# A change to a kernel

A Trainium2 kernel in raw Bass. Each change is traced through the code before it is run; then its result is given, and at the end why.

## The inputs

From the reference program:

~~~python
D_MODEL = 1024
BATCH = 1
SEQ = 256
DEPTH = 1
CHUNK = 64
MEM_LEN = 256
FOX_HEADS = 8
FOX_HEAD_DIM = 64
FOX_WIDTH = FOX_HEADS * FOX_HEAD_DIM
POOL_WIDTH = D_MODEL - FOX_WIDTH
POOL_WINDOWS = (2, 4, 8, 16)
POOL_GROUPS = len(POOL_WINDOWS)
POOL_GROUP_DIM = POOL_WIDTH // POOL_GROUPS
IN_COLS = 3 * FOX_WIDTH + POOL_WIDTH + FOX_HEADS
MEM_HEADS = 4
MEM_HEAD_DIM = 128
MEM_WIDTH = MEM_HEADS * MEM_HEAD_DIM
D_FF = ((-(-8 * D_MODEL // 3) + 255) // 256) * 256
Q_BLOCK = 128
EPS = 1e-6
DEPTH_2 = 2
N_A_LAYERS = DEPTH_2 // 2
N_B_LAYERS = DEPTH_2 - N_A_LAYERS
HEAD_DIM = 64
N_HEADS = D_MODEL // (2 * HEAD_DIM)
D_FF_2 = 2816
CONV_WIDTH = 3
NORM_EPS = 1e-6
_drawn_inputs = setup_inputs
def setup_inputs(seed=0):
    out = dict(first_inputs(seed))
    for name, value in second_inputs(seed + 1).items():
        if name != "x":
            out[name + "_2"] = value
    return out
def setup_inputs(seed=0):
    import zlib
    import numpy as np
    out = dict(_drawn_inputs(seed))
    spreads = {}
    factors = {'g_q_fox': 3.135,
     'g_k_fox': 3.151,
     'g_mem_q': 6.713,
     'g_mem_kv': 4.337,
     'g_q_mem': 6.553,
     'g_k_mem': 6.325,
     'g_ffn': 5.26,
     'kv_norm_g_2': 28.392,
     'attn_subln_g_2': 39.512,
     'norm_g_2': 6.601,
     'attn_lambda_2': 8.0}
    for name, (base, spread) in spreads.items():
        noise = np.random.default_rng([zlib.crc32(name.encode()), seed]).standard_normal(out[name].shape)
        drawn = base * np.exp(spread * noise) if base else spread * noise
        out[name] = __import__('jax').numpy.asarray(drawn.astype(out[name].dtype))
    for name, factor in factors.items():
        out[name] = (out[name] * factor).astype(out[name].dtype)
    return out
~~~

## The kernel

This version passes the check below. Parts that the changes do not touch are left out, as marked.

~~~python
import math
from contextlib import ExitStack
import numpy as np
import concourse.bass as bass
from concourse import mybir
F32 = mybir.dt.float32
F32R = mybir.dt.float32r
ALU = mybir.AluOpType
ACT = mybir.ActivationFunctionType
AX = mybir.AxisListType
P = 128
S = 256
TOKS = S // P
D = 1024
KD = D // P
HALF = 512
FOX_H, FOX_DH = 8, 64
MEM_H, MEM_DH = 4, 128
DIFF_H, DIFF_DH = 8, 64
# ... lines 20 to 28 left out
U_CIN, U_COUT = 86, 98
U_K, U_Q0, U_V0, U_Q1, U_V1, U_O = 168, 172, 174, 176, 178, 180
# ... lines 31 to 47 left out
ST = {n: i for i, n in enumerate(["h0", "mem", "h1", "h2", "h3", "y0", "h4", "y1", "h5", "y2", "h6", "y3",
# ... lines 49 to 55 left out
G_MIX, G_MEMKV, G_MEMQ, G_FFN, G_KV, G_POOL, G_SUB, G_QF, G_KF, G_QM, G_KM = (
# ... lines 57 to 61 left out
def build(nc, a, out):
    lambda_init = 0.8 - 0.6 * math.exp(-0.3)
    SUB_M = 1.0 / (1.0 - lambda_init) ** 2
    slopes = [2.0 ** (-8.0 * (h + 1) / DIFF_H) for h in range(DIFF_H)]
    ctx = ExitStack()
    with ctx:
        def sb(name, shape, dt=F32):
            return ctx.enter_context(nc.sbuf_tensor(name, shape, dt))
        def sem(name):
            return ctx.enter_context(nc.semaphore(name))
# ... lines 72 to 79 left out
        QT = sb("QT", [P, 8, S])
        KT = sb("KT", [P, 8, S])
        VD = sb("VD", [P, TOKS, D])
# ... lines 83 to 117 left out
        RS = sb("row_rstd", [P, len(ST), TOKS])
        HS = sb("head_squares", [P, 5, 16])
        HV = sb("head_var", [P, 5, 16])
        HR = sb("head_rstd", [P, 5, 16])
# ... lines 122 to 137 left out
        qz_g = [QT[:, :, :].rearrange("p (c m) t -> p m c t", m=2),
# ... lines 139 to 153 left out
        B = [ctx.enter_context(nc.psum_tensor(f"B{i}", [P, HALF], F32)) for i in range(6)]
        T = [ctx.enter_context(nc.psum_tensor(f"T{i}", [P, HALF], F32)) for i in range(2)]
        PAIR = [(B[0], B[1]), (B[2], B[3]), (B[4], B[5])]
# ... lines 157 to 170 left out
        w_hi, w_lo, w_used = sem("w_hi_written"), sem("w_lo_written"), sem("w_unit_used")
# ... lines 172 to 188 left out
        ssq, rstd = sem("row_squares_summed"), sem("row_rstd_ready")
# ... lines 190 to 201 left out
        ev_a, ev_d = sem("group_evacuated_tok0"), sem("group_evacuated_tok1")
        hn_sq, hn_sum, hn_r, hn_x = sem("head_squared"), sem("head_summed"), sem("head_rstd"), sem("head_normed")
        ht, ht_a, ht_d = sem("heads_turned"), sem("heads_T_bank0_out"), sem("heads_T_bank1_out")
# ... lines 205 to 212 left out
        at_s, at_x, at_e, at_r, at_c, at_v = (sem("scores_done"), sem("row_max_ready"),
                                                    sem("exp_done"), sem("probs_turned"), sem("probs_T_out"),
                                                    sem("values_done"))
        at_o, at_a = sem("attention_out"), sem("diff_probs_ready")
# ... lines 217 to 221 left out
        qz_ok = sem("query_halves_zeroed")
# ... lines 223 to 230 left out
        M_S, M_X, M_E, M_R = FOX_H, 2 * FOX_H, 2 * FOX_H, FOX_H
        D_S, D_X, D_E, D_R = M_S + MEM_H, M_X + MEM_H, M_E + 2 * MEM_H, M_R + MEM_H
        HT_QF, HT_KF, HT_KM, HT_QM, HT_KD, HT_QD = 0, 1, 2, 3, 4, 6
        FEED_U, FEED_B = (1, 2, 5, 6), (3, 4, 7, 8)
        EV_IN, EV_MEMKV, EV_CIN, EV_K, EV_Q0, EV_V0, EV_Q1, EV_V1 = 0, 4, 6, 12, 14, 15, 16, 17
# ... lines 236 to 240 left out
        def _(sp):
# ... lines 242 to 274 left out
            for n in range(4):
# ... lines 276 to 278 left out
                sp.dma_start(raw[n // 2][:, c:c + 2 * HALF].rearrange("p (k c) -> p k c", k=2),
                             w_in[:, 2 * n:2 * n + 2, 0:HALF]).then_inc(in_w0[n], 16)
# ... lines 281 to 306 left out
            for t in range(TOKS):
                for half in range(2):
                    sp.wait_ge(h_up, h_ready("out", t, half))
                    sp.dma_start(out[0, t * P:t * P + P, half * HALF:half * HALF + HALF],
                                 h[:, t, half * HALF:half * HALF + HALF]).then_inc(out_done, 16)
            sp.wait_ge(out_done, 64)
        @block.gpsimd
        def _(pool):
# ... lines 315 to 372 left out
            def row_stat(name):
                s = ST[name]
                for t in range(TOKS):
# ... lines 376 to 378 left out
                    pool.tensor_tensor(RS[:, s, t:t + 1], v, mhalf[:, 0:1], ALU.pow).then_inc(rstd, 1)
# ... lines 380 to 388 left out
            pool.wait_ge(ht, 2 * HT_KF + 2)
# ... lines 390 to 394 left out
            for t in range(TOKS):
                c = slice(t * MEM_H, t * MEM_H + MEM_H)
                pool.wait_ge(hn_sum, 3 + t + 1)
                link(pool.tensor_scalar(HV[:, 3, c], HS[:, 3, c], 1.0 / MEM_DH, EPS, ALU.mult, ALU.add))
                link(pool.tensor_tensor(HV[:, 3, c], HV[:, 3, c], mhalf[:, 0:MEM_H], ALU.pow))
                pool.tensor_tensor(HR[:, 3, c], HV[:, 3, c], RS[:, ST["h1"], t:t + 1].to_broadcast([P, MEM_H]),
                                   ALU.mult).then_inc(hn_r, 1)
# ... lines 402 to 407 left out
            for n, g in enumerate((2, 4)):
                pool.wait_ge(ev_a, EV_CIN + g + 1)
                pool.wait_ge(ev_d, EV_CIN + g + 1)
                pool.tensor_tensor(conv_places[g - 1], conv_places[g - 1], conv_places[g], ALU.mult).then_inc(conv_p, 1)
            row_stat("y1")
            post_gain(2, 0, 5)
# ... lines 414 to 434 stand in the diff
                pool.wait_ge(at_e, D_E + 8 * (p + 1))
                e = epsl[:, c].rearrange("p (t h) -> p t h", t=2)
                link(pool.tensor_tensor(e, l0, l0, ALU.mult))
                pool.tensor_scalar(epsl[:, c], epsl[:, c], SUB_M * EPS, 0.0, ALU.mult, ALU.add).then_inc(eps_l, 1)
                pool.wait_ge(hn_sum, HN_D + p + 1)
                pool.tensor_tensor(HR[:, 4, c], HV[:, 4, c], mhalf[:, 0:4], ALU.pow).then_inc(hn_r, 1)
# ... lines 441 to 445 left out
        def _(act):
            act.dma_start(ident[:, :], a["c_ident"]).then_inc(in_id, 16)
            act.dma_start(grow2[0:8, :], a["g_mix"][0].rearrange("(k c) -> k c", c=P)).then_inc(in_xgain, 16)
            def split(u, slot, n, to=None):
                act.wait_ge(w_loaded[slot], 32 * (n + 1) if slot == 2 else 32 * n)
                if to == RING:
                    act.wait_ge(w_used, u - RING)
                elif not (isinstance(u, int) and u < RING):
                    act.wait_ge(w_used, u - RING + 1)
                act.activation(whi[slot if to is None else to][:, :], raw[slot][:, :], ACT.Copy).then_inc(w_hi, 1)
# ... lines 456 to 459 left out
            def turned_hi(name, gain_cols, t, k0=0, k1=KD):
                for k in range(k0, min(k1, CHUNKS[name])):
# ... lines 462 to 464 left out
                    act.activation(xhi[:, k, t * P:t * P + P], turn_banks(name)[k // 2][:, (k % 2) * P:(k % 2) * P + P], ACT.Copy,
                                   scale=gains[:, g:g + 1]).then_inc(xt_hi, 1)
            def tok_squares(stat, src, t, waits):
                for half in range(2):
                    if waits:
                        act.wait_ge(*waits[half])
                    if ST[stat] or half or t:
                        act.wait_ge(ssq, 4 * ST[stat] + 2 * t + half)
                    act.activation(junk[:, :], src(t, half), ACT.Square, scale=math.sqrt(MEAN[stat] / D),
                                   accum_out=SS[:, ST[stat], t, half:half + 1]).then_inc(ssq, 1)
            def h_squares(stat, reader, t):
                waits = [(in_x[t], 16)] * 2 if reader == "x" else [(h_up, h_ready(reader, t, half)) for half in range(2)]
                tok_squares(stat, lambda t, half: h[:, t, half * HALF:half * HALF + HALF], t, waits)
# ... lines 478 to 491 left out
            def evac(e, u_last, dst, pair, stat):
                act.wait_ge(w_used, u_last + 1)
                act.wait_ge(rstd, 2 * ST[stat] + 1)
                act.activation(dst, pair[0][:, :], ACT.Copy, scale=RS[:, ST[stat], 0:1]).then_inc(ev_a, 1)
            def head_square(n, src, e):
                act.wait_ge(ev_a, e + 1)
                act.wait_ge(ev_d, e + 1)
# ... lines 499 to 501 left out
            def heads_out(n, dst, gain_col=None, scale=1.0, bank=T[0]):
                act.wait_ge(ht, 2 * n + 1)
                g = scale if gain_col is None else gains[:, gain_col:gain_col + 1]
                act.activation(dst, bank[:, :].rearrange("p (c t) -> p c t", c=2), ACT.Copy, scale=g)\
                    .then_inc(ht_a, 1)
            def mem_round_hi(r):
                t, k0 = r // 2, 4 * (r % 2)
                act.wait_ge(mem_t, r + 1)
                for j in range(4):
                    g = G_MEMKV + k0 + j
                    act.activation(yhi[:, k0 + j, t * P:t * P + P], T[1][:, j * P:j * P + P], ACT.Copy,
                                   scale=gains[:, g:g + 1]).then_inc(mem_hi, 1)
            def mem_squares(t):
                tok_squares("mem", lambda t, half: nat[:, t, half * HALF:half * HALF + HALF], t, [(in_mem[t], 16)] * 2)
            def fill_evac(g, dst, stat):
                act.wait_ge(fill_tok0, g + 1)
                act.wait_ge(rstd, 2 * ST[stat] + 1)
                act.activation(dst, FILL[0][:, :], ACT.Copy, scale=RS[:, ST[stat], 0:1]).then_inc(ev_a, 1)
            def fox_queries_out():
                act.wait_ge(ht, 2 * HT_QF + 1)
                act.wait_ge(qz_ok, 2)
                for m in range(2):
                    r = slice(m * FOX_DH, m * FOX_DH + FOX_DH)
                    ins = act.activation(qz_g[0][r, m, 0:2, :], T[0][r, :].rearrange("p (c t) -> p c t", c=2), ACT.Copy,
                                         scale=gains[r, G_QF:G_QF + 1])
                ins.then_inc(ht_a, 1)
            def probs_out(r0, i, cols, bank=None):
# ... lines 529 to 532 left out
                act.activation(pT[i % 2][:, 0:cols], src[:, 0:cols], ACT.Copy).then_inc(at_c, 1)
            def causal_exp(x0, i, src, sign=1.0):
                act.wait_ge(at_x, x0 + 2 * i + 2)
                for t, c0, c1 in ((0, 0, 128), (1, 128, 384)):
                    col = 2 * i + t
                    act.activation(probs[i % 4][:, c0:c1], src[:, c0:c1], ACT.Exp,
                                   bias=nmax[:, col:col + 1], scale=sign, accum_out=lsum[:, col:col + 1]).then_inc(at_e, 1)
# ... lines 540 to 544 left out
            act.activation(junk[:, 0:P], work[:, 0:P], ACT.Copy).then_inc(zero_ok, 1)
            act.wait_ge(zero_ok, 2)
            act.wait_ge(gain_ok, 2)
            for k in range(KD):
# ... lines 549 to 552 left out
                act.activation(whi[k // 4][:, c], raw[k // 4][:, c], ACT.Copy).then_inc(w0_hi, 1)
# ... lines 554 to 560 left out
            act.activation(wfhi[:, :, :], wf[:, :, :], ACT.Copy).then_inc(wf_hi_s, 1)
# ... lines 562 to 566 left out
            act.activation(fT[:, :], T[0][0:FOX_H, 0:S], ACT.Copy).then_inc(f_raw, 1)
            split_at(4, 5)
            act.wait_ge(f_out, 3)
            act.activation(fl[:, 2, :], fl[:, 1, :], ACT.Exp, scale=-1.0).then_inc(f_act, 1)
# ... lines 571 to 587 left out
            for i in range(FOX_H):
# ... lines 589 to 608 left out
                elif i == 6:
                    act.wait_ge(py_done, 1)
                    act.wait_ge(w_used, U_IN + 8)
                    for g in range(4):
                        act.activation(xhi[:, 4 + g, :], B[g // 2][:, g % 2 * S:g % 2 * S + S], ACT.Copy,
                                       scale=gains[:, G_POOL + g:G_POOL + g + 1]).then_inc(pool_hi, 1)
# ... lines 615 to 625 left out
            def query_squares(t):
# ... lines 627 to 629 left out
                act.activation(SQ[:, t * HALF:t * HALF + HALF], MQB[t][:, :], ACT.Square,
                               scale=RS[:, ST["h1"], t:t + 1]).then_inc(hn_sq, 1)
# ... lines 632 to 637 left out
            def mem_probs_out(t):
                if t:
                    act.wait_ge(at_v, FOX_H + 2)
                for g in range(2):
                    act.wait_ge(at_r, M_R + 2 * t + g + 1)
                    act.activation(pT[g][:, :], T[g][:, :], ACT.Copy).then_inc(at_c, 1)
# ... lines 644 to 654 left out
            act.wait_ge(ht, 2 * HT_QM + 1)
            act.activation(QT[:, 0:4, 0:P], T[0][:, :].rearrange("p (c t) -> p c t", c=4), ACT.Copy,
                           scale=gains[:, G_QM:G_QM + 1]).then_inc(ht_a, 1)
# ... lines 658 to 663 left out
            act.wait_ge(rstd, 2 * ST["mem"] + 1)
            act.activation(memV[:, 0, :], MVB[0][:, :], ACT.Copy, scale=RS[:, ST["mem"], 0:1]).then_inc(ev_a, 1)
# ... lines 666 to 678 left out
            def kv_round_hi(r):
                t, k0 = r // 2, 4 * (r % 2)
                act.wait_ge(kv_t, r + 1)
                for j in range(4):
                    g = G_KV + k0 + j
                    ins = act.activation(yhi[:, k0 + j, t * P:t * P + P], T[1][:, j * P:j * P + P], ACT.Copy,
                                         scale=gains[:, g:g + 1])
                ins.then_inc(kv_hi, 1)
            def ffn(f, stat, reader, gain, k0=0, kv=False):
# ... lines 688 to 691 left out
                def gate_of(j, u, pair):
                    act.wait_ge(w_used, u + 1)
                    if not (isinstance(j, int) and j == 0 and f == 0):
                        act.wait_ge(act_ok, 2 * (FJ * f + j))
                    for t in range(TOKS):
                        act.activation(gate[:, t, :], pair[t][:, 0:256], ACT.Silu,
                                       scale=RS[:, ST[stat], t:t + 1]).then_inc(gate_ok, 1)
                def act_out(j, hi=ahi[:, :]):
                    act.wait_ge(act_t, FJ * f + j + 1)
                    act.activation(hi, T[0][:, :], ACT.Copy).then_inc(act_hi, 1)
                split_at(u0 + 3)
                act.wait_ge(rstd, 2 * ST[stat] + 2)
# ... lines 704 to 732 left out
            def conv_u_out(p):
# ... lines 734 to 740 left out
                for k in (2 * p, 2 * p + 1):
                    ins = act.activation(convx[:, k, :], u[:, k % 2, :], ACT.Copy,
                                         scale=gains[:, G_CONV + 16 + k:G_CONV + 17 + k])
                ins.then_inc(conv_u, 1)
            def conv_hi(p):
                act.wait_ge(conv_x, p + 1)
                act.wait_ge(w_used, U_CIN + 11 if p < 2 else U_CIN + 12)
                act.activation(xhi[:, 2 * p:2 * p + 2, :], convx[:, 2 * p:2 * p + 2, :], ACT.Copy).then_inc(xt_hi, 2)
# ... lines 749 to 759 left out
            split_at(U_COUT, U_COUT + 1)
# ... lines 761 to 767 left out
            split_at(*range(U_COUT + 2, U_COUT + 6))
            sum_squares("y1", "ffn2", U_COUT + 3, (), n2(0, 4), early=8)
            ffn(2, "h5", "ffn2", n2(0, 4), k0=8)
            sum_squares("y2", "ffn3", U_FFN[2] + 32, (), n2(1, 0), early=8)
            ffn(3, "h6", "ffn3", n2(1, 0), 8, kv=True)
            sum_squares("y3", "q", U_FFN[3] + 32)
            def q_round_hi(j):
                act.wait_ge(q_t, j + 1)
                for c in range(2):
                    g = n2(1, 2) + 2 * j + c
                    ins = act.activation(xhi[:, 2 * j + c, :], T[j % 2][:, c * S:c * S + S], ACT.Copy,
                                         scale=gains[:, g:g + 1])
# ... lines 780 to 791 stand in the diff
                h_squares("h7", "q", t)
            evac(EV_K, U_K + 1, k_nat[0][:, 0, :], PAIR[2], "h6")
            q_round_hi(0)
            q_round_hi(1)
            split_at(U_Q0)
            q_round_hi(2)
            q_round_hi(3)
            split_at(U_Q0 + 1)
            evac(EV_K + 1, U_K + 3, k_nat[1][:, 0, :], PAIR[0], "h6")
            heads_out(HT_KD, KT[:, 0:2, :], bank=B[4])
            split_at(U_V0)
            heads_out(HT_KD + 1, KT[:, 4:6, :])
            split_at(U_V0 + 1)
            evac(EV_Q0, U_Q0 + 1, q_nat[0][:, 0, :], PAIR[1], "h7")
            split_at(U_Q1)
            queries_out(0, T[0])
            split_at(U_Q1 + 1)
            evac(EV_V0, U_V0 + 1, VD[:, 0, 0:HALF], PAIR[0], "h6")
            def o_squares(p):
                act.wait_ge(at_v, D_R + 2 * p + 2)
                if p >= 2:
                    act.wait_ge(hn_sum, HN_D + p - 1)
                act.activation(osq[:, p % 2, :], B[p][:, :], ACT.Square).then_inc(hn_sq, 1)
            def heads_hi(p):
                act.wait_ge(ao_t, p + 1)
                act.activation(xhi[:, 2 * p:2 * p + 2, :], T[1][:, :].rearrange("p (c t) -> p c t", c=2), ACT.Copy,
                               scale=gains[:, G_SUB:G_SUB + 1]).then_inc(ao_hi, 1)
            def diff_exp(m):
                if m >= 4:
                    act.wait_ge(at_r, D_R + m // 2 - 1)
                causal_exp(D_X, m, scores[m % 4], -1.0)
            diff_exp(0)
            diff_exp(1)
            split_at(U_V1)
# ... lines 826 to 828 left out
            split_at(U_V1 + 1)
            diff_exp(4)
            evac(EV_Q1, U_Q1 + 1, q_nat[1][:, 0, :], PAIR[1], "h7")
            probs_out(D_R, 1, 384, T[0])
            diff_exp(5)
            queries_out(1, T[1])
            diff_exp(6)
            probs_out(D_R, 2, 384, T[0])
            diff_exp(7)
# ... lines 838 to 852 stand in the diff
            diff_exp(13)
            split_at(U_O + 2)
            o_squares(2)
            diff_exp(14)
            diff_exp(15)
            probs_out(D_R, 6, 384, T[0])
            split_at(U_O + 3)
            probs_out(D_R, 7, 384, T[0])
            heads_hi(2)
            o_squares(3)
            split_at(U_O + 4)
            heads_hi(3)
# ... lines 865 to 869 left out
        def _(dve):
# ... lines 871 to 884 left out
            def turned_lo(name, gain_cols, t, k0=0, k1=KD):
                for k in range(k0, min(k1, CHUNKS[name])):
# ... lines 887 to 890 left out
                    dve.scalar_tensor_tensor(out=xlo[:, k, x], in0=turn_banks(name)[k // 2][:, (k % 2) * P:(k % 2) * P + P],
                                             scalar=gains[:, g:g + 1], in1=xhi[:, k, x].bitcast(F32),
                                             op0=ALU.mult, op1=ALU.subtract).then_inc(xt_lo, 1)
# ... lines 894 to 904 left out
            def evac(e, u_last, dst, pair, stat):
                dve.wait_ge(w_used, u_last + 1)
                dve.wait_ge(rstd, 2 * ST[stat] + 2)
                dve.tensor_scalar(dst, pair[1][:, :], RS[:, ST[stat], 1:2], None, ALU.mult).then_inc(ev_d, 1)
# ... lines 909 to 912 left out
            def head_scale(n, x, heads, dh):
                dve.wait_ge(hn_r, n + 1)
                v = x.rearrange("p t (h d) -> p t h d", d=dh)
                for t in range(TOKS):
                    r = HR[:, n, t * heads:(t + 1) * heads].unsqueeze(2).to_broadcast([P, heads, dh])
                    dve.tensor_tensor(v[:, t], v[:, t], r, ALU.mult).then_inc(hn_x, 1)
            def heads_out(n, dst, gain_col=None, scale=1.0, bank=T[1]):
                dve.wait_ge(ht, 2 * n + 2)
                g = scale if gain_col is None else gains[:, gain_col:gain_col + 1]
                dve.tensor_scalar(dst, bank[:, :].rearrange("p (c t) -> p c t", c=2), g, None, ALU.mult)\
                    .then_inc(ht_d, 1)
# ... lines 924 to 928 left out
            def post_update(b, stat, reader, t, pairs=PAIR):
# ... lines 930 to 933 left out
                for half in range(2):
                    c = slice(half * HALF, half * HALF + HALF)
                    dve.wait_ge(ssq, 4 * ST[stat] + 2 * t + half + 1)
                    ins = dve.tensor_tensor(tmp[:, half, :], pairs[half][t][:, :], gpost[:, c], ALU.mult)
                link(ins)
                dve.wait_ge(rstd, 2 * ST[stat] + t + 1)
                for half in range(2):
                    c = slice(half * HALF, half * HALF + HALF)
                    dve.scalar_tensor_tensor(out=h[:, t, c], in0=tmp[:, half, :], scalar=RS[:, ST[stat], t:t + 1],
                                             in1=h[:, t, c], op0=ALU.mult, op1=ALU.add).then_inc(h_up, 1)
# ... lines 944 to 947 left out
            dve.memset(qz_g[0][FOX_DH:P, 0], 0.0).then_inc(qz_ok, 1)
            dve.memset(qz_g[0][0:FOX_DH, 1], 0.0).then_inc(qz_ok, 1)
# ... lines 950 to 952 left out
            def mem_round_lo(r):
                t, k0 = r // 2, 4 * (r % 2)
                dve.wait_ge(mem_hi, 4 * r + 4)
                for j in range(4):
                    g, x = G_MEMKV + k0 + j, slice(t * P, t * P + P)
                    dve.scalar_tensor_tensor(out=ylo[:, k0 + j, x], in0=T[1][:, j * P:j * P + P],
                                             scalar=gains[:, g:g + 1], in1=yhi[:, k0 + j, x].bitcast(F32),
                                             op0=ALU.mult, op1=ALU.subtract).then_inc(mem_lo, 1)
            def fill_evac(unit, dst, stat):
                dve.wait_ge(w_used, unit + 1)
                dve.wait_ge(rstd, 2 * ST[stat] + 2)
                dve.tensor_scalar(dst, FILL[1][:, :], RS[:, ST[stat], 1:2], None, ALU.mult).then_inc(ev_d, 1)
# ... lines 965 to 976 left out
            def masked_max(i, src, mask, scale):
                for t, c0, c1 in ((0, 0, 128), (1, 128, 384)):
                    col = 2 * i + t
                    dve.tensor_tensor_reduce(out=scores[i % 4][:, c0:c1], in0=src[:, c0:c1], in1=mask[:, c0:c1],
                                             op0=ALU.add, op1=ALU.min, scale=scale, scalar=3.0e38,
                                             accum_out=nmax[:, col:col + 1]).then_inc(at_x, 1)
            def row_max(i, src):
                for t, c0, c1 in ((0, 0, 128), (1, 128, 384)):
                    col = 2 * i + t
                    dve.tensor_reduce(nmax[:, col:col + 1], src[:, c0:c1], AX.X, ALU.max, negate=True)\
                        .then_inc(at_x, 1)
# ... lines 988 to 1157 left out
            dve.wait_ge(w_used, U_MV1 + 1)
            dve.wait_ge(rstd, 2 * ST["mem"] + 2)
            dve.tensor_scalar(memV[:, 1, :], MVB[1][:, :], RS[:, ST["mem"], 1:2], None, ALU.mult).then_inc(ev_d, 1)
            dve.wait_ge(ht, 2 * HT_QM + 2)
            dve.tensor_scalar(QT[:, 0:4, P:2 * P], T[0][:, :].rearrange("p (c t) -> p c t", c=4), gains[:, G_QM:G_QM + 1],
                              None, ALU.mult).then_inc(ht_d, 1)
# ... lines 1164 to 1187 left out
            def ffn(f, stat, reader, gain, update=lambda t: None, late_split=None, kv=False):
# ... lines 1189 to 1192 left out
                def act_of(j, pair):
                    for t in range(TOKS):
                        dve.wait_ge(gate_ok, 2 * (FJ * f + j) + t + 1)
                        dve.scalar_tensor_tensor(out=actn[:, t, :], in0=pair[t][:, 256:512],
                                                 scalar=RS[:, ST[stat], t:t + 1], in1=gate[:, t, :],
                                                 op0=ALU.mult, op1=ALU.mult).then_inc(act_ok, 1)
                def act_out(j, hi=ahi[:, :], lo=alo[:, :]):
                    dve.wait_ge(act_hi, FJ * f + j + 1)
                    dve.tensor_tensor(lo, T[0][:, :], hi.bitcast(F32), ALU.subtract).then_inc(act_lo, 1)
                split_at(u0 + 3)
                dve.wait_ge(rstd, 2 * ST[stat] + 2)
# ... lines 1204 to 1244 left out
            def conv_gate(p):
# ... lines 1246 to 1248 left out
                dve.tensor_tensor(x, T[p % 2][:, :].rearrange("p (k t) -> p k t", k=2), x, ALU.mult).then_inc(conv_x, 1)
# ... lines 1250 to 1269 left out
            split_at(U_COUT, U_COUT + 1)
# ... lines 1271 to 1279 left out
            split_at(*range(U_COUT + 2, U_COUT + 6))
            ffn(2, "h5", "ffn2", n2(0, 4), lambda t: post_update(1, "y1", "ffn2", t))
            ffn(3, "h6", "ffn3", n2(1, 0), lambda t: post_update(2, "y2", "ffn3", t), kv=True)
            def q_round_lo(j):
                dve.wait_ge(q_hi, j + 1)
                for c in range(2):
                    g = n2(1, 2) + 2 * j + c
                    ins = dve.scalar_tensor_tensor(out=xlo[:, 2 * j + c, :], in0=T[j % 2][:, c * S:c * S + S],
                                                   scalar=gains[:, g:g + 1], in1=xhi[:, 2 * j + c, :].bitcast(F32),
                                                   op0=ALU.mult, op1=ALU.subtract)
# ... lines 1290 to 1301 stand in the diff
            split_at(U_K + 2, U_K + 3)
            evac(EV_K, U_K + 1, k_nat[0][:, 1, :], PAIR[2], "h6")
            q_round_lo(0)
            q_round_lo(1)
            split_at(U_Q0)
            q_round_lo(2)
            q_round_lo(3)
            split_at(U_Q0 + 1)
            evac(EV_K + 1, U_K + 3, k_nat[1][:, 1, :], PAIR[0], "h6")
            heads_out(HT_KD, KT[:, 2:4, :], bank=B[5])
            split_at(U_V0)
            heads_out(HT_KD + 1, KT[:, 6:8, :])
            split_at(U_V0 + 1)
            evac(EV_Q0, U_Q0 + 1, q_nat[0][:, 1, :], PAIR[1], "h7")
            split_at(U_Q1)
            queries_out(0, T[1])
            split_at(U_Q1 + 1)
            evac(EV_V0, U_V0 + 1, VD[:, 1, 0:HALF], PAIR[0], "h6")
            def combine(i):
                p0, p1 = probs[2 * i % 4], probs[(2 * i + 1) % 4]
                l0, l1 = slice(4 * i, 4 * i + 2), slice(4 * i + 2, 4 * i + 4)
                dve.wait_ge(at_e, D_E + 4 * i + 4)
                link(dve.reciprocal(linv[:, l1], lsum[:, l1]))
                link(dve.scalar_tensor_tensor(out=linv[:, l0], in0=lsum[:, l0], scalar=lam4[:, 0:1], in1=linv[:, l1],
                                              op0=ALU.mult, op1=ALU.mult))
                for t, c0, c1 in ((0, 0, 128), (1, 128, 384)):
                    dve.scalar_tensor_tensor(out=p0[:, c0:c1], in0=p1[:, c0:c1],
                                             scalar=linv[:, 4 * i + t:4 * i + t + 1], in1=p0[:, c0:c1],
                                             op0=ALU.mult, op1=ALU.add).then_inc(at_a, 1)
            def o_sum(p):
                c = slice(4 * p, 4 * p + 4)
                dve.wait_ge(hn_sq, HN_D + p + 1)
                link(dve.tensor_reduce(HS[:, 4, c], osq[:, p % 2, :].rearrange("p (h d) -> p h d", d=2 * DIFF_DH), AX.X,
                                       ALU.add))
                dve.wait_ge(eps_l, p + 1)
                dve.scalar_tensor_tensor(out=HV[:, 4, c], in0=HS[:, 4, c], scalar=SUB_M / (2 * DIFF_DH),
                                         in1=epsl[:, c], op0=ALU.mult, op1=ALU.add).then_inc(hn_sum, 1)
            def o_norm(p):
                dve.wait_ge(hn_r, HN_D + p + 1)
                r = HR[:, 4, 4 * p:4 * p + 4].rearrange("p (t h) -> p t h", t=TOKS).unsqueeze(3)
                dve.tensor_tensor(nat[:, :, p * S:p * S + S].rearrange("p t (h d) -> p t h d", d=P),
                                  B[p][:, :].rearrange("p (t h d) -> p t h d", t=TOKS, d=P),
                                  r.to_broadcast([P, TOKS, 2, P]), ALU.mult).then_inc(at_o, 1)
            def heads_lo(p):
                dve.wait_ge(ao_hi, p + 1)
                x = slice(2 * p, 2 * p + 2)
                dve.scalar_tensor_tensor(out=xlo[:, x, :], in0=T[1][:, :].rearrange("p (c t) -> p c t", c=2),
                                         scalar=gains[:, G_SUB:G_SUB + 1], in1=xhi[:, x, :].bitcast(F32),
                                         op0=ALU.mult, op1=ALU.subtract).then_inc(ao_lo, 1)
            def diff_max(m):
                if m < 2 * DIFF_H:
                    dve.wait_ge(at_s, D_S + m + 1)
                    if m >= 4:
                        dve.wait_ge(at_e, D_E + 2 * m - 6)
                    masked_max(m, B[4 + m % 2], dist, -slopes[m // 2])
            dve.wait_ge(in_dist, 16)
            diff_max(0)
            diff_max(1)
            diff_max(2)
            combine(0)
            diff_max(3)
            split_at(U_V1)
            diff_max(4)
            combine(1)
            diff_max(5)
            split_at(U_V1 + 1)
            evac(EV_Q1, U_Q1 + 1, q_nat[1][:, 1, :], PAIR[1], "h7")
            diff_max(6)
            combine(2)
            diff_max(7)
            o_sum(0)
            diff_max(8)
# ... lines 1374 to 1389 stand in the diff
            split_at(U_O + 1)
            diff_max(14)
            combine(6)
            diff_max(15)
            o_sum(2)
            split_at(U_O + 2)
            combine(7)
# ... lines 1397 to 1407 left out
        def _(pe):
# ... lines 1409 to 1416 left out
            def product(bank, s, c, k, t, first, last, hi=xhi, lo=xlo):
                x = slice(t * P, t * P + P)
                pe.matmul(bank[:, :], lo[:, k, x], whi[s][:, c], start=first, stop=False)
                pe.matmul(bank[:, :], hi[:, k, x], wlo[s][:, c], start=False, stop=False)
                return pe.matmul(bank[:, :], hi[:, k, x], whi[s][:, c], start=False, stop=last)
            def columns(k):
                return slice(k % 4 * HALF, k % 4 * HALF + HALF)
            def k_unit(u, banks, k0, hi=xhi, lo=xlo):
# ... lines 1425 to 1428 left out
                ins.then_inc(w_used, 1)
# ... lines 1430 to 1432 left out
            def first_group(u, name, banks, src, waits, halves=False, tok0=None, turned=False, turn_at=(5, 7)):
# ... lines 1434 to 1437 left out
                for t in range(TOKS):
                    for k in range(KD):
# ... lines 1440 to 1445 left out
                        if t and k % 4 == 3:
                            ins.then_inc(w_used, 1)
# ... lines 1448 to 1455 left out
            def last_group(u, banks, nxt):
                for t in range(TOKS):
                    for k in range(KD):
# ... lines 1459 to 1464 left out
                        if t and k % 4 == 3:
                            ins.then_inc(w_used, 1)
# ... lines 1467 to 1470 left out
            def evacuated(e):
                pe.wait_ge(ev_a, e + 1)
                pe.wait_ge(ev_d, e + 1)
            def heads_turn(n, src, banks=T):
                for b in range(2):
# ... lines 1476 to 1480 left out
                    ins.then_inc(ht, 1)
            def t_free_heads(n):
                pe.wait_ge(ht_a, n + 1)
                pe.wait_ge(ht_d, n + 1)
# ... lines 1485 to 1492 left out
            def fill(n0, n1):
                for n in range(n0, n1):
# ... lines 1495 to 1503 left out
                    elif m == 4 and g:
                        pe.wait_ge(ev_d, EV_P + g)
                    if n == 16:
                        pe.wait_ge(mem_lo, 16)
                    hi, lo = (yhi, ylo) if g else (xhi, xlo)
                    ins = product(FILL[t], u % RING, columns(k), k, t, k == 0, k == KD - 1, hi, lo)
                    if m % 8 == 7:
                        ins.then_inc(w_used, 1)
# ... lines 1512 to 1784 left out
            def ffn(f, reader, waits, kv=False, turned=False, nxt=None):
# ... lines 1786 to 1794 left out
                def down(slot, t, half, first=False, last=False):
                    hi, lo = (last_hi, last_lo) if last else (ahi, alo)
# ... lines 1797 to 1821 left out
                def down_step(i, first):
# ... lines 1823 to 1826 left out
                    ins.then_inc(w_used, 1)
# ... lines 1828 to 1850 left out
                down(u % RING, 1, 1).then_inc(w_used, 1)
# ... lines 1852 to 1858 left out
                down(last % RING, 1, 1, last=True).then_inc(w_used, 1)
# ... lines 1860 to 1896 left out
            for k in range(KD):
                if k % 4 == 0:
                    pe.wait_ge(w_lo, U_COUT + k // 4 - 1)
                if k % 2 == 0:
                    pe.wait_ge(xt_lo, XT["cout"] + k + 2)
                for t in range(TOKS):
                    ins = product(PAIR[0][t], (U_COUT + k // 4) % RING, columns(k), k, t, k == 0, k == KD - 1)
                if k % 4 == 3:
                    ins.then_inc(w_used, 1)
                if k < 2:
                    conv_feed(k + 2, True)
            last_group(U_COUT + 2, PAIR[1], "ffn2")
# ... lines 1909 to 1918 left out
            def triples(u, banks, n0, n1, hi, lo):
                for n in range(n0, n1):
# ... lines 1921 to 1924 left out
                    ins = product(banks[t], (u + n // 8) % RING, columns(k), k, t, k == 0, k == KD - 1, hi, lo)
                    if m == 7:
                        ins.then_inc(w_used, 1)
            def out_heads(half, k, t):
                u = U_O + half + (0 if k < 4 else 2)
                ins = product(AO[half][t], u % RING, columns(k), k, t, k == 0, k == KD - 1)
                if k == KD - 1 or k == 3 and t:
                    ins.then_inc(w_used if t else tok0_done, 1)
            def heads_pair(p):
                pe.wait_ge(at_o, 4 + p + 1)
                if p:
                    pe.wait_ge(ao_lo, p)
                for c in range(2):
                    for t in range(TOKS):
# ... lines 1939 to 1958 stand in the diff
                causal_values(i, o[:, 0], o[:, 1], VD[:, :, i * P:i * P + P])
            pe.wait_ge(kv_lo, 4)
            k_unit(U_K, PAIR[2], 0, yhi, ylo)
            k_unit(U_K + 1, PAIR[2], 4, yhi, ylo)
            for t in range(TOKS):
                pe.wait_ge(h_up, h_ready("q", t, 1))
            q_round(0)
# ... lines 1966 to 1971 left out
            heads_turn(HT_KD, k_nat[0], PAIR[2])
# ... lines 1973 to 1975 left out
            heads_turn(HT_KD + 1, k_nat[1])
            k_unit(U_Q0 + 1, PAIR[1], 4)
            k_unit(U_V0, PAIR[0], 0, yhi, ylo)
            evacuated(EV_Q0)
            t_free_heads(HT_KD + 1)
            heads_turn(HT_QD, q_nat[0])
# ... lines 1982 to 1988 stand in the diff
                nonlocal q_done, v_done
                if i < 2:
                    n = FILL_Q[i][part]
                    triples(U_Q1, PAIR[1], q_done, q_done + n, xhi, xlo)
                    q_done += n
                elif i < 6:
                    n = FILL_V[i - 2][part]
                    if v_done == 0:
                        evacuated(EV_Q1)
                    triples(U_V1, PAIR[1], v_done, v_done + n, yhi, ylo)
                    v_done += n
# ... lines 2000 to 2006 stand in the diff
                        if k == 0:
                            heads_pair(1)
                elif i == 6:
                    if part == 0:
                        pe.wait_ge(ao_lo, 2)
                    for k in ((3,) if part else (2,)):
# ... lines 2013 to 2018 left out
                    for k in ((2, 3) if part else (0, 1)):
                        out_heads(1, k, 0)
            def turn_late_queries(b):
                for c in range(2):
                    for t in range(TOKS):
                        ins = pe.transpose(T[1][:, (2 * c + t) * P:(2 * c + t) * P + P],
# ... lines 2025 to 2031 stand in the diff
                elif i == 3:
                    pe.wait_ge(ht_a, HT_QD + 2)
                    turn_late_queries(1)
                if i == 1:
# ... lines 2036 to 2044 stand in the diff
                    evacuated(EV_V1)
                    diff_values(4)
                pe.wait_ge(at_a, 2 * i + 2)
                if i:
                    pe.wait_ge(at_c, D_R + i)
                causal_turn(i, probs[2 * i % 4], at_r, T[0])
# ... lines 2051 to 2054 left out
            diff_values(DIFF_H - 1)
# ... lines 2056 to 2112 left out
~~~

## The check

Each version is built for the chip and then run in the instruction-level simulator with its race detector on. The run must end, and the outputs must be finite and agree with the reference within bounds. A version can fail by a data race, a semaphore race, a deadlock, NaN or inf, wrong values, a read of memory that it has not written, or a refusal by the build. The simulator fills memory that was never written with NaN and refuses most reads of bytes that still belong to an earlier tile.

## Change 1, to the kernel above

~~~diff
--- before.py
+++ after.py
@@ -414,21 +414,10 @@
             row_stat("h5")
             row_stat("y2")
             post_gain(3, 1, 1)
-            pool.wait_ge(w_used, U_COUT + 4)
-            pool.memset(qz_g[0][DIFF_DH:P, 0], 0.0).then_inc(qz_ok, 1)
-            pool.wait_ge(qz_ok, 3)
-            pool.memset(qz_g[0][0:DIFF_DH, 1], 0.0).then_inc(qz_ok, 1)
-            pool.wait_ge(qz_ok, 4)
             row_stat("h6")
             row_stat("y3")
             post_gain(4, 1, 3)
             row_stat("h7")
-            pool.wait_ge(ht, 2 * HT_KD + 4)
-            pool.wait_ge(rstd, 2 * ST["h7"] + 2)
-            pool.memset(qz_g[1][DIFF_DH:P, 0], 0.0).then_inc(qz_ok, 1)
-            pool.wait_ge(qz_ok, 5)
-            pool.memset(qz_g[1][0:DIFF_DH, 1], 0.0).then_inc(qz_ok, 1)
-            pool.wait_ge(qz_ok, 6)
             for p in range(4):
                 c = slice(4 * p, 4 * p + 4)
                 l0 = lsum[:, 8 * p:8 * p + 8].rearrange("p (h c t) -> p c t h", c=2, t=2)[:, 0]
@@ -780,12 +769,9 @@
                 ins.then_inc(q_hi, 1)
             def queries_out(g, bank):
                 act.wait_ge(ht, 2 * (HT_QD + g) + 1)
-                act.wait_ge(qz_ok, 2 * g + 4)
-                for m in range(2):
-                    r = slice(m * DIFF_DH, m * DIFF_DH + DIFF_DH)
-                    for c in range(2):
-                        ins = act.activation(qz_g[g][r, m, c, :], bank[r, c * S:c * S + S], ACT.Copy,
-                                             scale=DIFF_DH ** -0.5 / slopes[4 * g + c])
+                for c in range(2):
+                    ins = act.activation(QT[:, 4 * g + c, :], bank[:, c * S:c * S + S], ACT.Copy,
+                                         scale=DIFF_DH ** -0.5 / slopes[4 * g + c])
                 ins.then_inc(ht_a, 1)
             split_at(U_K + 2, U_K + 3)
             for t in range(TOKS):
@@ -838,15 +824,20 @@
             o_squares(0)
             split_at(U_O)
             diff_exp(8)
+            act.wait_ge(ht, 2 * (HT_QD + 1) + 2)
+            for c in range(2):
+                ins = act.activation(QT[:, 6 + c, :], T[1][:, c * S:c * S + S], ACT.Copy, scale=DIFF_DH ** -0.5 / slopes[6 + c])
+            ins.then_inc(ht_a, 1)
             probs_out(D_R, 3, 384, T[0])
             diff_exp(9)
+            o_squares(1)
             split_at(U_O + 1)
-            o_squares(1)
             diff_exp(10)
             heads_hi(0)
             probs_out(D_R, 4, 384, T[0])
             diff_exp(11)
             evac(EV_V1, U_V1 + 1, VD[:, 0, HALF:D], PAIR[1], "h6")
+            act.activation(VD[:, 1, HALF:D], PAIR[1][1][:, :], ACT.Copy, scale=RS[:, ST["h6"], 1:2]).then_inc(ev_d, 1)
             diff_exp(12)
             heads_hi(1)
             probs_out(D_R, 5, 384, T[0])
@@ -1290,12 +1281,9 @@
                 ins.then_inc(q_lo, 1)
             def queries_out(g, bank):
                 dve.wait_ge(ht, 2 * (HT_QD + g) + 2)
-                dve.wait_ge(qz_ok, 2 * g + 4)
-                for m in range(2):
-                    r = slice(m * DIFF_DH, m * DIFF_DH + DIFF_DH)
-                    for c in (2, 3):
-                        ins = dve.tensor_scalar(qz_g[g][r, m, c, :], bank[r, (c - 2) * S:(c - 1) * S],
-                                                DIFF_DH ** -0.5 / slopes[4 * g + c], None, ALU.mult)
+                for c in (2, 3):
+                    ins = dve.tensor_scalar(QT[:, 4 * g + c, :], bank[:, (c - 2) * S:(c - 1) * S],
+                                            DIFF_DH ** -0.5 / slopes[4 * g + c], None, ALU.mult)
                 ins.then_inc(ht_d, 1)
             post_update(3, "y3", "q", 0)
             post_update(3, "y3", "q", 1)
@@ -1374,16 +1362,14 @@
             o_norm(0)
             combine(3)
             diff_max(9)
-            queries_out(1, T[1])
             split_at(U_O)
             diff_max(10)
             combine(4)
+            diff_max(11)
             o_sum(1)
-            diff_max(11)
             heads_lo(0)
             o_norm(1)
             diff_max(12)
-            evac(EV_V1, U_V1 + 1, VD[:, 1, HALF:D], PAIR[1], "h6")
             combine(5)
             diff_max(13)
             heads_lo(1)
@@ -1939,20 +1925,20 @@
                         ins = pe.transpose(T[1][:, (2 * c + t) * P:(2 * c + t) * P + P],
                                            nat[:, t, (2 * p + c) * P:(2 * p + c) * P + P], ident[:, :])
                 ins.then_inc(ao_t, 1)
-            def diff_scores(m):
-                if m >= 2 * DIFF_H:
+            def diff_scores(c):
+                if c >= DIFF_H:
                     return
-                c = m // 2
-                if m >= 2:
-                    pe.wait_ge(at_x, D_X + 2 * m - 2)
-                if m == DIFF_H:
-                    pe.wait_ge(qz_ok, 6)
+                if c:
+                    pe.wait_ge(at_x, D_X + 4 * c)
+                if c == 4:
                     pe.wait_ge(ht_a, HT_QD + 2)
-                b = B[4 + m % 2]
-                q = qz_g[c // 4][:, m % 2, c % 4, :]
                 for t, lo, width in ((0, 0, P), (1, P, S)):
-                    ins = pe.matmul(b[:, lo:lo + width], q[:, t * P:t * P + P], KT[:, c, 0:width], start=True, stop=True)
-                ins.then_inc(at_s, 1)
+                    for m in range(2):
+                        r = slice(64 * m, 64 * m + 64)
+                        ins = pe.matmul(B[4 + m][:, lo:lo + width], QT[r, c, t * P:t * P + P], KT[r, c, 0:width],
+                                        start=True, stop=True)
+                        if t:
+                            ins.then_inc(at_s, 1)
             def diff_values(i):
                 pe.wait_ge(at_c, D_R + i + 1)
                 o = B[i // 2][:, :].rearrange("p (t h d) -> p t h d", t=TOKS, d=P)[:, :, i % 2, :]
@@ -1982,7 +1968,6 @@
             k_unit(U_V0 + 1, PAIR[0], 4, yhi, ylo)
             t_free_heads(HT_QD)
             diff_scores(0)
-            diff_scores(1)
             triples(U_Q1, PAIR[1], 0, 3, xhi, xlo)
             q_done, v_done = 3, 0
             def fill(i, part):
@@ -2000,7 +1985,6 @@
                 if i == 5 and part == 1:
                     pe.wait_ge(w_lo, U_O - 1)
                     pe.wait_ge(ao_lo, 1)
-                    pe.wait_ge(at_o, 6)
                     for k in (0, 1):
                         out_heads(0, k, 0)
                         out_heads(0, k, 1)
@@ -2025,7 +2009,7 @@
                                            q_nat[1][:, t, (2 * b + c) * P:(2 * b + c) * P + P], ident[:, :])
                 ins.then_inc(ht, 1)
             for i in range(DIFF_H):
-                diff_scores(2 * i + 2)
+                diff_scores(i + 1)
                 fill(i, 0)
                 if i == 2:
                     turn_late_queries(0)
@@ -2036,9 +2020,8 @@
                     evacuated(EV_V0)
                 if i and i != 5:
                     diff_values(i - 1)
-                diff_scores(2 * i + 3)
                 if i == 4:
-                    pe.wait_ge(ht_d, HT_QD + 2)
+                    pe.wait_ge(ht_a, HT_QD + 3)
                     heads_pair(0)
                 fill(i, 1)
                 if i == 5:
~~~

### Trace

1. The diff, hunk by hunk.
 - Pool: both memset pairs on `qz_g[0]` and `qz_g[1]` go, with waits on `w_used` U_COUT+4, `qz_ok` 3 to 6, `ht` 2*HT_KD+4 and `rstd` h7.
 - ACT `queries_out`: writes `QT[:, 4g+c, :]` for c = 0, 1 over 128 partitions, with no `qz_ok` wait.
 - ACT stream: after `diff_exp(8)` it writes QT[6] and QT[7] from T[1] and increments `ht_a`. `o_squares(1)` moves before the split of U_O+1. ACT evacuates B[3] into VD token 1 and increments `ev_d`.
 - DVE `queries_out`: c = 2, 3 go to QT.
 - DVE stream: `queries_out(1)` and the EV_V1 evacuation go; `diff_max(11)` moves before `o_sum(1)`.
 - PE `diff_scores(c)`: one call per head, with two 64-row matmuls per token into B[4] and B[5].
 - PE stream: `diff_scores(1)` and the second call in the loop go; the wait `at_o` 6 goes; `ht_d` HT_QD+2 becomes `ht_a` HT_QD+3.

2. Memsets. Do zeros still matter? The old product contracted 128 rows with one half zeroed. The new one takes `r = slice(64 * m, 64 * m + 64)` of both QT and KT, so m=0 contracts rows 0-63 and m=1 rows 64-127. Zeros are no longer needed. The fox part keeps `act.wait_ge(qz_ok, 2)` and its DVE memsets. Other readers of 3 to 6 in the printed lines were all removed.

3. Coverage of QT. Group 0: ACT writes 0, 1 and DVE writes 2, 3. Group 1: ACT `queries_out(1)` writes 4, 5, and the added block writes 6, 7. KT is written by `heads_out` for 0:2, 2:4, 4:6 and 6:8. Every head has its operands. Scale for 6 and 7 is `slopes[6 + c]`, equal to the old `slopes[4 * g + c]` with c = 2, 3.

4. Order of QT reads. Head 0 follows `t_free_heads(HT_QD)`, which covers heads 0-3. Head 4 is at i=3 and waits `ht_a` HT_QD+2, met by ACT's group-1 increment. Head 6 is at i=5; at i=4 PE has waited `ht_a` HT_QD+3, the added block's increment. That wait also frees T[1] before `heads_pair(0)`. The added block waits `ht` 2*(HT_QD+1)+2, from the second late turn at i=3. Closed.

5. Score counts. For head c, `at_s` rises once per m at t=1, so m=0 gives 2c+1 and m=1 gives 2c+2. DVE waits D_S+m+1 with m global. The Trainium skill's TensorE page says matmuls complete in program order, so count 2c+1 means the B[4] product is finished. The two row tiles write different banks, so the row-tile bank rule is kept. Reuse waits `at_x` D_X+4c: c=1 needs 4 (max 0, 1), c=4 needs 16, c=7 needs 28. All are earlier maxima.

6. Deadlock? At i=3 top, head 4 needs max 7 and `queries_out(1)`; that ACT item follows `diff_exp(5)`, whose scores came at i=1. ACT then does exp 8, waits for the late turn (i=3, which needs only HT_QD+2), then `probs_out` 3. At i=4 top, head 5 needs max 9. DVE's max 10 and 11 need head 5 and exps 6, 7. `combine(4)` needs exp 9, which precedes `o_squares(1)`. `o_squares(1)` needs values 3, issued at i=4 after `at_c` D_R+4 from `probs_out` 3. `o_sum(1)` needs that square. No cycle appears.

7. VD token 1. The new ACT read is of PAIR[1][1] = B[3] after `evac` waited `w_used` U_V1+2, and PE increments that at the end of V1. The `RS` column for h6 token 1 was made before h7's, and ACT already waited `rstd` for h7 in EV_Q0; Pool's stream puts `row_stat("h6")` first. `ev_d` now has an ACT increment after DVE ones: PE passed `evacuated(EV_Q1)` before V1 began, so DVE's last increment is already ordered before it. PE waits on both in `evacuated(EV_V1)`. PSUM to SBUF on ACT is legal.

8. The removed `pe.wait_ge(at_o, 6)`. `at_o` 5 is `o_norm(0)`, and 6 is `o_norm(1)`, which reads B[1] through `B[p][:, :]`. At i=5, part 1, PE runs `out_heads(0, 0, 0)` and `out_heads(0, 0, 1)` into AO[0][0] and AO[0][1]. The definition of AO is left out. Which banks can they be? B[4], B[5] hold head 6's scores, just issued. B[2], B[3] hold V1, whose evacuation is waited only after this fill. T[0] takes the probability turns, and T[1] the head turns in `heads_pair(1)`, called between the products. That leaves B[0] and B[1], and the removed wait fits B[1].

9. Does another wait cover `o_norm(1)`? PE's waits up to there include:
 - `at_x` D_X+24 at i=5 top: max 11, placed before `o_sum(1)`.
 - `at_a` 10 at i=4: `combine(4)`, earlier still.
 - `w_lo` U_O-1: the split of U_O, earlier.
 - `ao_lo` 1: `heads_lo(0)`, which stands directly before `o_norm(1)` on DVE.
 - `at_o` 5 in `heads_pair(0)`.
 None of these lies after `o_norm(1)`. The `at_o` 6 wait inside `heads_pair(1)` comes after `out_heads(0, k, 1)` with k=0, which is already too late for the first write of B[1]. `evacuated(EV_V1)` is also after.

10. Is ACT's read of B[1] covered? `o_squares(1)` feeds `hn_sq`, `o_sum(1)` waits on it, and `heads_lo(0)` follows with `ao_lo` 1. That read is ordered. DVE's read in `o_norm(1)` is not: it also waits `hn_r` from Pool, while PE may start as soon as `heads_lo(0)` increments. The first token product of three matmuls goes to the other bank, then `start=True` overwrites B[1]. The PSUM page warns that a TensorE write and a VectorE read on one bank and quadrant collide.

11. Weighing. Scores, queries, VD and the counts close. The unclosed place is PE's first token-1 output product against `o_norm(1)` on B[1], on every schedule without a happens-before. Wrong values could follow, but the race detector should object first. The remaining doubt is the unseen definition of AO, narrowed by occupancy. The forecast is a data race.

Verdict before the run: it fails with a data race (chance of passing: 10 in 100).

### Result

The version failed with a data race.

~~~text
PsumBankConflict: PSUM bank conflict (core 0): PE WRITE(B1) and the earlier DVE READ(B1) both use PSUM bank 1, partitions 0-31, and nothing orders them: the earlier instruction is DVE instruction #738 and engine PE is only synchronized with DVE instructions through #737.
Prior Instruction I-3188 : DVE TensorTensor wait:S[head_rstd]>=7 out=[dt.float32@nat_set+256:[[2048, 128], [1024, 2], [1, 256]]] in=[dt.float32@B1_set:[[512, 128], [1, 512]], dt.float32@head_rstd_set+68:[[80, 128], [1, 4], [0, 128]]] op=AluOpType.mult  update:S[attention_out]++1
Current Instruction I-6866 :  PE Matmult out=[dt.float32@B1_set:[[512, 128], [1, 512]]] in=[dt.float32r@w_hi0_set:[[2048, 128], [1, 512]], dt.float32r@xt_lo_set+128:[[2048, 128], [1, 128]]] start_tensor_calc=True stop_tensor_calc=False tile_size=(128, 128) tile_position=(0, 0) 
~~~

## Trying a fix

Steps 8 and 9 found it: DVE #738 is `o_norm(1)` reading B1, while PE knows DVE only through #737, the `heads_lo(0)` behind `ao_lo` 1. The repair must order PE after `at_o` 6 before its first token-1 output product; later waits come too late.

~~~diff
--- before.py
+++ after.py
@@ -1986,4 +1986,5 @@
                     pe.wait_ge(w_lo, U_O - 1)
                     pe.wait_ge(ao_lo, 1)
+                    pe.wait_ge(at_o, 6)
                     for k in (0, 1):
                         out_heads(0, k, 0)
~~~

`at_o` 6 is the completion of `o_norm(1)`, so its read of B1 precedes the overwrite. That item needs head-5 scores, values 3 and head pair 0, all issued by i=4, plus Pool's statistics, so no cycle arises. `heads_pair(1)` later waits for the same count. The remaining risk is a second fault behind the first, in the moved V1 evacuation or in left-out lines; the printed counts for both close. Chance of passing: 90 in 100.

The patched version passed the check.

The pass confirms that the restored `pe.wait_ge(at_o, 6)` removes the conflict and that no second fault stood behind it in the simulator; the patched version was not run on a chip. The patch cures the fault and keeps the rest of the change. It gives up the overlap of `out_heads(0, 0, 0)` with `o_norm(1)`; the wait could likely stand before `out_heads(0, k, 1)` instead, which was not tried.

## Why change 1 failed

The rule is the message's: two engines' accesses to one PSUM bank and quadrant must be ordered. In the kernel before the change, `pe.wait_ge(at_o, 6)` did this, because the reading instruction itself carries that increment.

A chip could be harmed (not run). The Trainium skill's PSUM page says a TensorE write meeting a VectorE read there raises an error and mostly gives the reader wrong data. If PE wrote first, the read would get output products.

The trace in hindsight. Steps 8 and 9 decided it, and both hold: the first names the removed wait, the second shows that none of the PE waits it lists before the overwrite lies after `o_norm(1)`. Step 8 placed `AO[0]` in B[0] and B[1] by elimination, since its definition is left out; the message confirms B1 for token 1. The no-cycle finding of step 6 was not tested beyond the point of the stop in the first run; the patched version keeps the change's order on every engine, adds the one wait and runs to its end.

To carry over. When a wait before a PSUM bank's reuse is removed, find the last access of that bank on each other engine and check that a wait still standing before the reuse counts an increment made by that access or ordered after it; a wait met by the instruction just before that access does not cover it.
